# A change to a kernel

A Trainium2 kernel in raw Bass. Each change is traced through the code before it is run; then its result is given, and at the end why.

## The inputs

From the reference program:

~~~python
D_MODEL = 1024
BATCH = 1
SEQ = 256
DEPTH = 2
GRID_W = 64
HEAD_DIM = 64
EPS = 1e-6
ROPE_THETA = 10000.0
Q_BLOCK = 128
NEG_INF = -1e30
NA_HEADS = 4
NA_WIN_ROWS = 8
NA_WIN_COLS = 16
GQA_Q_HEADS = 6
GQA_KV_HEADS = 2
DIL_GROUPS = ((128, 1), (512, 4), (2048, 16))
DIL_HEADS_PER_GROUP = 2
DIL_HEADS = len(DIL_GROUPS) * DIL_HEADS_PER_GROUP
QA_W = NA_HEADS * HEAD_DIM
QB_W = GQA_Q_HEADS * HEAD_DIM
QC_W = DIL_HEADS * HEAD_DIM
KA_W = NA_HEADS * HEAD_DIM
KB_W = GQA_KV_HEADS * HEAD_DIM
KC_W = DIL_HEADS * HEAD_DIM
Q_W = QA_W + QB_W + QC_W
KV_W = KA_W + KB_W + KC_W
N_BRANCHES = 3
GATE_W = N_BRANCHES * D_MODEL
IN_W = Q_W + 2 * KV_W + GATE_W
BR_A = NA_HEADS * HEAD_DIM
BR_B = GQA_Q_HEADS * HEAD_DIM
BR_C = DIL_HEADS_PER_GROUP * HEAD_DIM
BRANCH_W = BR_A + BR_B + BR_C
FFN_DIM = 2816
N_EXPERTS = 8
TOP_K = 2
EXPERT_DIM = 3584
kernel_name = 'hybrid_gated_mixer_encoder'
_drawn_inputs = setup_inputs
def setup_inputs(seed: int = 0) -> dict:
    key = jax.random.key(seed)
    ks = jax.random.split(key, 12)
    n_dense = (DEPTH + 1) // 2
    n_moe = DEPTH // 2
    f32 = jnp.float32
    nrm = jax.random.normal
    x = nrm(ks[0], (BATCH, SEQ, D_MODEL), f32)
    norm_gains = 1.0 + 0.1 * nrm(ks[1], (DEPTH, 2, D_MODEL), f32)
    w_in = nrm(ks[2], (DEPTH, D_MODEL, IN_W), f32) * D_MODEL ** -0.5
    qk_gains = 1.0 + 0.1 * nrm(ks[3], (DEPTH, 3, 2, HEAD_DIM), f32)
    na_rpb = 0.1 * nrm(ks[4], (DEPTH, NA_HEADS, 2 * NA_WIN_ROWS - 1, 2 * NA_WIN_COLS - 1), f32)
    branch_scale = jnp.concatenate([
        jnp.full((BR_A,), BR_A ** -0.5, f32),
        jnp.full((BR_B,), BR_B ** -0.5, f32),
        jnp.full((BR_C,), BR_C ** -0.5, f32)])
    w_branch = nrm(ks[5], (DEPTH, BRANCH_W, D_MODEL), f32) * branch_scale[None, :, None]
    w_out = nrm(ks[6], (DEPTH, D_MODEL, D_MODEL), f32) * D_MODEL ** -0.5
    ffn_w_gu = nrm(ks[7], (n_dense, D_MODEL, 2 * FFN_DIM), f32) * D_MODEL ** -0.5
    ffn_w_down = nrm(ks[8], (n_dense, FFN_DIM, D_MODEL), f32) * FFN_DIM ** -0.5
    moe_router = nrm(ks[9], (n_moe, D_MODEL, N_EXPERTS), f32) * D_MODEL ** -0.5
    moe_w_gu = nrm(ks[10], (n_moe, N_EXPERTS, D_MODEL, 2 * EXPERT_DIM), f32) * D_MODEL ** -0.5
    moe_w_down = nrm(ks[11], (n_moe, N_EXPERTS, EXPERT_DIM, D_MODEL), f32) * EXPERT_DIM ** -0.5
    return {'x': x, 'norm_gains': norm_gains, 'w_in': w_in, 'qk_gains': qk_gains,
            'na_rpb': na_rpb, 'w_branch': w_branch, 'w_out': w_out,
            'ffn_w_gu': ffn_w_gu, 'ffn_w_down': ffn_w_down, 'moe_router': moe_router,
            'moe_w_gu': moe_w_gu, 'moe_w_down': moe_w_down}
def setup_inputs(seed=0):
    import zlib
    import numpy as np
    out = dict(_drawn_inputs(seed))
    spreads = {}
    factors = {}
    for name, (base, spread) in spreads.items():
        noise = np.random.default_rng([zlib.crc32(name.encode()), seed]).standard_normal(out[name].shape)
        drawn = base * np.exp(spread * noise) if base else spread * noise
        out[name] = __import__('jax').numpy.asarray(drawn.astype(out[name].dtype))
    for name, factor in factors.items():
        out[name] = (out[name] * factor).astype(out[name].dtype)
    return out
~~~

## The kernel

This version passes the check below. Parts that the changes do not touch are left out, as marked.

~~~python
from contextlib import ExitStack
import numpy as np
import concourse.bass as bass
from concourse import mybir
F32 = mybir.dt.float32
F32R = mybir.dt.float32r
I32 = mybir.dt.int32
ALU = mybir.AluOpType
ACT = mybir.ActivationFunctionType
AX_X = mybir.AxisListType.X
P = 128
SEQ, D_MODEL, DEPTH = 256, 1024, 2
BLOCKS = SEQ // P
DC = D_MODEL // P
HEAD = 64
GRID_W = 64
# ... lines 17 to 20 left out
NA_HEADS, NA_WIN_ROWS, NA_WIN_COLS = 4, 8, 16
RPB_ROWS, RPB_COLS = 2 * NA_WIN_ROWS - 1, 2 * NA_WIN_COLS - 1
GQA_Q, GQA_KV = 6, 2
GQA_REP = GQA_Q // GQA_KV
DIL_GROUPS = ((128, 1), (512, 4), (2048, 16))
DIL_PER_GROUP = 2
DIL_HEADS = len(DIL_GROUPS) * DIL_PER_GROUP
Q_HEADS = NA_HEADS + GQA_Q + DIL_HEADS
K_HEADS = NA_HEADS + GQA_KV + DIL_HEADS
QK_HEADS = Q_HEADS + K_HEADS
# ... lines 31 to 33 left out
GATE_W = 3 * D_MODEL
BRANCH_W = (NA_HEADS + GQA_Q + DIL_PER_GROUP) * HEAD
OC = BRANCH_W // P
FFN = 2816
EXPERTS, EXPERT_DIM = 8, 3584
# ... lines 39 to 41 left out
COLS = 512
QKV_TILES = 2 * QKV_W // COLS
GATE_TILES = GATE_W // 256
BRANCH_TILES = D_MODEL // 256
OUT_TILES = DC // 2
# ... lines 47 to 57 left out
C_IDENT = 0
# ... lines 59 to 68 left out
def softmax_units():
    v0 = 0
    units = []
    for c in range(DIL_PER_GROUP):
        tiles = [((NA_HEADS + GQA_Q) // 2 + g, Q_HEADS // 2 + (NA_HEADS + GQA_KV) // 2 + g, c)
                 for g in range(len(DIL_GROUPS))]
        vcols = [v0 + (NA_HEADS + GQA_KV + g * DIL_PER_GROUP + c) * HEAD for g in range(len(DIL_GROUPS))]
# ... lines 76 to 78 left out
    for j in range(GQA_REP):
        for kv in range(GQA_KV):
            units.append(([(NA_HEADS // 2 + j, (Q_HEADS + NA_HEADS) // 2, kv)],
                          [v0 + (NA_HEADS + kv) * HEAD],
                          (NA_HEADS + kv * GQA_REP + j) * HEAD, "B"))
    return units
UNITS = softmax_units()
NU = len(UNITS)
# ... lines 87 to 94 stand in the diff
        tiles += [("qkv", layer, n) for n in range(QKV_TILES)]
        tiles += [("gate", layer, n) for n in range(GATE_TILES)]
        for n in range(BRANCH_TILES):
            tiles.append(("branch", layer, n))
# ... lines 99 to 115 left out
DENSE = dense_tiles()
MOE = moe_tiles()
ND = len(DENSE)
PLACE = {t: n for n, t in enumerate(DENSE)}
WIDTH = [OC * 256 if kind == "branch" else TILE for kind, _, _ in DENSE] + [TILE] * len(MOE)
# ... lines 121 to 126 stand in the diff
    dense_loads += [0] * (MOE_RING - DENSE_RING)
    with ExitStack() as ctx:
# ... lines 129 to 134 left out
        def sem(name):
            return ctx.enter_context(nc.semaphore(name))
        bank = [ctx.enter_context(nc.psum_tensor(f"bank{i}", [P, 512], F32)) for i in range(8)]
# ... lines 138 to 160 left out
        with ExitStack() as early:
# ... lines 162 to 167 left out
            prob_area = sb("prob_area", BLOCKS * 3 * SEQ, F32, early)
# ... lines 169 to 174 left out
        raw_slot = [raw[:, :] for raw, _ in slots]
        lo_slot = [lo[:, :] for _, lo in slots]
        hi_slot = [w_hi[:, s * TILE:(s + 1) * TILE] for s in range(HI_RING)]
        v_sb = v_area[:, :].rearrange("p (b n) -> p b n", b=BLOCKS)
        gatesT = gate_area[:, :].rearrange("p (i t) -> p i t", t=SEQ)
# ... lines 180 to 186 stand in the diff
        oT = pair(b_hi, b_lo, OC * SEQ, SEQ)
        mergedT = pair(a_hi, a_lo, DC * SEQ, SEQ)
        ffn_actT = [v.rearrange("p (s j) t -> p s j t", s=2) for v in pair(a_hi, a_lo, 4 * SEQ, SEQ)]
        pickedT = pair(a_hi, a_lo, DC * SLOTS, SLOTS)
        actT = [v.rearrange("p (f j) t -> p f j t", f=2) for v in pair(b_hi, b_lo, 2 * JB * SLOTS, SLOTS)]
        qkT = qkT_area[:, :].rearrange("p (c t) -> p c t", t=SEQ)
# ... lines 193 to 195 left out
        gate_yc = [a[:, 2 * SEQ:3 * SEQ] for a in (score_area, prob_area)]
        gate_yab = [a[:, 3 * SEQ:4 * SEQ] for a in (score_area, prob_area)]
        gate_sum = [a[:, 4 * SEQ:5 * SEQ] for a in (score_area, prob_area)]
        rope_a, rope_b = prob_area[:, :], probT_area[:, :]
        probT = probT_area[:, :].rearrange("p (c t) -> p c t", t=SEQ)
# ... lines 201 to 208 left out
        rsum = exp_rsum[:, :].rearrange("p (u b) -> p u b", b=BLOCKS)
        ident = cst[:, C_IDENT:C_IDENT + P]
# ... lines 211 to 231 left out
            return route[:, i * BLOCKS * EXPERTS:(i + 1) * BLOCKS * EXPERTS].rearrange("p (b e) -> p b e", b=BLOCKS)
        lg, eq, cand, is_first, lg2, is_second, sel, gate, rank, gate_t, rank_t = [route_tile(i) for i in range(11)]
        rank_x, gate_x = [v.rearrange("p b e -> p (b e)").rearrange("p (e b) -> p e b", b=BLOCKS) for v in (rank_t, gate_t)]
        def pick_tile(i):
            return pick[:, i * BLOCKS:(i + 1) * BLOCKS]
        x_loaded, ident_loaded, gains_loaded, cst_loaded = sem("x_loaded"), sem("ident_loaded"), sem("gains_loaded"), sem("cst_loaded")
        router_loaded, router_hi_ready, router_ready = sem("router_loaded"), sem("router_hi_ready"), sem("router_ready")
        logitsT_done, logitsT_ready = sem("logitsT_done"), sem("logitsT_ready")
        qk_gain_loaded, bias_loaded = sem("qk_gain_loaded"), sem("bias_loaded")
        slot_landed = [sem(f"slot{i}_landed") for i in range(MOE_RING)]
        hi_ready = sem("hi_ready")
        lo_ready = sem("lo_ready")
        w_used = sem("w_used")
        gainT_done, gainT_ready = sem("gainT_done"), sem("gainT_ready")
        sumsq_done, rstd_ready = sem("sumsq_done"), sem("rstd_ready")
        h_ready, xT_done = sem("h_ready"), sem("xT_done")
        hT_hi_ready, hT_ready = sem("hT_hi_ready"), sem("hT_ready")
        qkv_done, square_done, ss_done, qkv_copied = sem("qkv_done"), sem("square_done"), sem("ss_done"), sem("qkv_copied")
# ... lines 250 to 263 stand in the diff
            sem("logits_done"), sem("gap_ready"), sem("gap_exp"), sem("sel_ready"), sem("rank_done"), sem("most_ready"))
        choose_ready, weigh_ready, picked_done, picked_ready = (
            sem("weigh_ready"), sem("choose_ready"), sem("picked_done"), sem("picked_ready"))
        picked_hi, act_hi = sem("picked_hi"), sem("act_hi")
        gain_row_loaded, h_scaled = sem("gain_row_loaded"), sem("h_scaled")
        banks_read = sem("banks_read")
        placeT_done, placeT_ready = sem("placeT_done"), sem("placeT_ready")
        silu_done, act_ready, actT_done, actT_ready = sem("silu_done"), sem("act_ready"), sem("actT_done"), sem("actT_ready")
        y_hi_ready, y_ready, scattered = sem("y_hi_ready"), sem("y_ready"), sem("scattered")
        dve_step = sem("dve_step")
        pool_step = sem("pool_step")
        expert_rank = sem("expert_rank")
        x_final, stored = sem("x_final"), sem("stored")
        block = ctx.enter_context(nc.Block())
        OVER = ROUNDS > 1
        def used(layer, kind, i):
            return PLACE[(kind, layer, i)] + 1
        def moe_used(item, j):
# ... lines 282 to 287 stand in the diff
            act.wait_ge(*landed)
            if free is not None:
                act.wait_ge(w_used, free)
            nc.scalar.copy(hi_slot[n % HI_RING][:, 0:WIDTH[n]], raw[:, 0:WIDTH[n]]).then_inc(hi_ready, 1)
        def split_lo(eng, n, slot, hi_count):
            eng.wait_ge(hi_ready, hi_count)
            raw, hi, lo = [v[:, 0:WIDTH[n]] for v in (raw_slot[slot], hi_slot[n % HI_RING], lo_slot[slot])]
            eng.tensor_tensor(lo, raw, hi, ALU.subtract).then_inc(lo_ready, 1)
        class Splitter:
            def __init__(self, eng, part):
                self.eng, self.part, self.next, self.next_moe = eng, part, 0, 0
            def dense(self, upto):
                for n in range(self.next, min(upto, ND)):
                    slot = n % DENSE_RING
                    if self.part == "hi":
                        split_hi(self.eng, n, (slot_landed[slot], 16 * (n // DENSE_RING + 1)), raw_slot[slot],
                                 n - HI_RING + 1 if n >= HI_RING else None)
                    else:
                        split_lo(self.eng, n, slot, n + 1)
                    self.next = n + 1
            def moe(self, item, upto):
                for j in range(self.next_moe, min(upto, MOE_TILES)):
                    n, slot = ND + j, moe_slot(j)
                    if self.part == "hi":
                        count = item * (16 * MOE_TILES // MOE_RING) + 16 * (dense_loads[slot] + j // MOE_RING + 1)
                        split_hi(self.eng, n, (slot_landed[slot], count), raw_slot[slot],
                                 item * MOE_TILES + (n - HI_RING + 1))
                    else:
                        split_lo(self.eng, n, slot, item * MOE_TILES + (n + 1))
                    self.next_moe = j + 1
                if upto >= MOE_TILES:
                    self.next_moe = 0
# ... lines 320 to 335 left out
        def _(sp):
            def source(kind, layer, n):
                def rows(w):
                    return w.rearrange("(c p) n -> p c n", p=P)
                if kind == "qkv":
                    col = n // 2 * COLS
# ... lines 342 to 344 left out
                if kind == "branch":
                    return rows(w_branch[layer])[:, :, n * 256:(n + 1) * 256]
                if kind == "out":
                    return rows(w_out[layer])[:, 2 * n:2 * n + 2, :]
                if kind == "d":
                    return rows(ffn_w_down[layer])[:, 2 * n:2 * n + 2, :]
                col = n * FFN_COLS + (FFN if kind == "u" else 0)
                return rows(ffn_w_gu[layer])[:, :, col:col + FFN_COLS]
            for b in range(BLOCKS):
                sp.dma_start(x[:, b, :], x_in[b * P:(b + 1) * P, :]).then_inc(x_loaded, 16)
            sp.dma_start(cst[:, C_IDENT:C_TRI], constants[:, C_IDENT:C_TRI]).then_inc(ident_loaded, 16)
            sp.dma_start(gain_rows[0:2 * DEPTH * DC, :], norm_gains.rearrange("l k (c p) -> (l k c) p", p=P))\
                .then_inc(gains_loaded, 16)
            for n, tile in enumerate(DENSE):
                if n == 2:
                    sp.dma_start(qk_gain[:, :], qk_gains.rearrange("l a b d -> l (a b d)")[0].partition_broadcast(P))\
                        .then_inc(qk_gain_loaded, 16)
                    sp.dma_start(attn_cst[:, :], constants[:, C_BAND:]).then_inc(cst_loaded, 16)
                    sp.dma_start(cst[:, C_TRI:], constants[:, C_TRI:C_BAND]).then_inc(cst_loaded, 16)
                    sp.dma_start(router, moe_router[0].rearrange("(c p) e -> p c e", p=P)).then_inc(router_loaded, 16)
                src = source(*tile)
                dst = raw_slot[n % DENSE_RING][:, 0:int(np.prod(src.shape[1:]))]
                if n >= DENSE_RING:
                    sp.wait_ge(w_used, n - DENSE_RING + 1)
                sp.dma_start(dst.rearrange("p (c n) -> p c n", c=src.shape[1]), src)\
                    .then_inc(slot_landed[n % DENSE_RING], 16)
            def load_tile(j, e):
# ... lines 372 to 375 left out
                else:
                    col = f * COLS + (EXPERT_DIM if kind == "u" else 0)
# ... lines 378 to 382 left out
            def load_first(before, e):
                for j in range(MOE_RING):
                    sp.wait_ge(w_used, moe_used(before, MOE_TILES - MOE_RING + j))
                    load_tile(j, e)
            def load_rest(item, e):
                for j in range(MOE_RING, MOE_TILES):
                    sp.wait_ge(w_used, moe_used(item, j - MOE_RING))
# ... lines 390 to 395 left out
            sp.wait_ge(merged_ready, DEPTH * DC)
            for j in range(MOE_RING - DENSE_RING):
                load_tile(j, 0)
            for j in range(DENSE_RING):
                sp.wait_ge(w_used, ND - DENSE_RING + j + 1)
                load_tile(MOE_RING - DENSE_RING + j, 0)
            load_round(0)
            if OVER:
                sp.wait_ge(most_ready, 1)
# ... lines 405 to 413 left out
        def _(pool):
            steps = [0]
            def own(ins):
                steps[0] += 1
                ins.then_inc(pool_step, 1)
                pool.wait_ge(pool_step, steps[0])
# ... lines 420 to 433 left out
            def norm_power(k):
                for b in range(BLOCKS):
                    col = slice(b, b + 1)
# ... lines 437 to 445 left out
            def rope_tables(layer):
                pool.wait_ge(qk_gain_loaded, 16 * (layer + 1))
                if layer == 0:
                    pool.wait_ge(cst_loaded, 2 * 16)
# ... lines 450 to 468 left out
            def bias_mask(layer):
                pool.wait_ge(bias_loaded, 16 * BLOCKS * 2 * NA_HEADS * (layer + 1))
                v = bias_sb[:, :].rearrange("p (n c) -> p n c", c=GRID_W)
                nc.gpsimd.tensor_tensor(v, v, colmask.unsqueeze(1).broadcast_to([P, v.shape[1], GRID_W]),
                                        ALU.add).then_inc(bias_ready, 1)
            for layer in range(DEPTH):
                first = PLACE[("qkv", layer, 0)]
# ... lines 476 to 488 left out
            for b in range(BLOCKS):
                nc.gpsimd.tensor_tensor(h[:, b, :], h[:, b, :], gain_row, ALU.mult).then_inc(h_scaled, 1)
        @block.scalar
        def _(act):
            for_gain = qk_gains.rearrange("l a b d -> l (a b d)")
            split = Splitter(act, "hi")
            def norm_squares(k):
                for b in range(BLOCKS):
                    if k == 0:
                        act.wait_ge(x_loaded, 16 * (b + 1))
                    if k:
                        act.wait_ge(x_ready, 4 * (k - 1) + 2 * (b + 1))
                        act.wait_ge(rstd_ready, BLOCKS * k)
                    nc.scalar.activation(h[:, b, :], x[:, b, :], ACT.Square,
                                         accum_out=sumsq[:, b:b + 1]).then_inc(sumsq_done, 1)
# ... lines 504 to 513 left out
            def qkv_out(layer):
                for i in range(QKV_TILES):
                    n, b = i // 2, i % 2
                    last_tile = used(layer, "qkv", 2 * n + 1)
# ... lines 518 to 529 left out
                    if 0 < width < COLS:
                        nc.scalar.copy(qk_sb[:, b, n * COLS:QK_W], bank[i % 4][:, 0:width])
                        nc.scalar.copy(v_sb[:, b, 0:COLS - width], bank[i % 4][:, width:]).then_inc(qkv_copied, 1)
                    elif width:
                        nc.scalar.copy(qk_sb[:, b, n * COLS:(n + 1) * COLS], bank[i % 4][:, :]).then_inc(qkv_copied, 1)
# ... lines 535 to 537 left out
            def gate_out(layer, p):
                last_tile = used(layer, "gate", p)
                split.dense(last_tile + 2)
                act.wait_ge(w_used, last_tile)
                nc.scalar.copy(gatesT[:, 2 * p:2 * p + 2, :].rearrange("p i t -> p (i t)"),
                               bank[4 + p % 2][:, :]).then_inc(gate_copied, 1)
            def exponents(layer, u):
                tiles, _, _, kind = UNITS[u]
                act.wait_ge(max_ready, NU * layer + u + 1)
# ... lines 547 to 556 left out
                last.then_inc(exp_done, 1)
            def probT_out(layer, u):
                for g in range(len(UNITS[u][0])):
                    s = SCORE_TILES.index((u, g))
                    act.wait_ge(probT_done, NS * layer + s + 1)
                    if g == 0 and NU * layer + u:
# ... lines 563 to 574 stand in the diff
                    act.wait_ge(tab_ready, layer + 1)
                    act.wait_ge(qk_ready, 4 * (layer + 1))
                    act.dma_start(qk_gain[:, :], for_gain[layer + 1].partition_broadcast(P))\
# ... lines 578 to 601 stand in the diff
                    act.dma_start(gain_row, norm_gains[layer, 1].partition_broadcast(P)).then_inc(gain_row_loaded, 16)
                norm_squares(2 * layer + 1)
# ... lines 604 to 625 left out
            def expert(item, e, more):
                def act_hi_part(f):
# ... lines 628 to 630 left out
                    nc.scalar.copy(actT[0][:, f % 2].rearrange("p j t -> p (j t)"), bank[6][:, :]).then_inc(act_hi, 1)
# ... lines 632 to 655 left out
        def _(dve):
            steps = [0]
            def own(ins):
                steps[0] += 1
                ins.then_inc(dve_step, 1)
                dve.wait_ge(dve_step, steps[0])
            def norm_apply(k):
                for b in range(BLOCKS):
                    dve.wait_ge(rstd_ready, BLOCKS * k + b + 1)
                    nc.vector.tensor_scalar(h[:, b, :], x[:, b, :], rstd[:, b:b + 1], None, ALU.mult).then_inc(h_ready, 1)
                if k == 0:
# ... lines 667 to 672 stand in the diff
                        out=hT[k % 2][1][:, c, :], in0=bank[4 + c % 4][:, c // 4 * SEQ:(c // 4 + 1) * SEQ],
                        scalar=gains[:, k, c:c + 1], in1=hT[k % 2][0][:, c, :], op0=ALU.mult, op1=ALU.subtract)
                    last.then_inc(hT_ready, 1)
            def head_sums(layer, i):
# ... lines 677 to 679 left out
                nc.vector.tensor_reduce(ss[:, b, 8 * n:8 * n + heads],
                                        square[i % 2][:, 0:heads * HEAD].rearrange("p (h d) -> p h d", d=HEAD),
                                        AX_X, ALU.add).then_inc(ss_done, 1)
# ... lines 683 to 702 left out
            def qk_norm_rope(layer, qk, splits_to):
                dve.wait_ge(head_rstd_ready, 2 * layer + qk + 1)
                dve.wait_ge(qkv_copied, QKV_TILES * layer + 4 * (qk + 1))
                if qk == 0:
                    dve.wait_ge(tab_ready, layer + 1)
                lo = 0 if qk == 0 else Q_HEADS
                na, nb, ncc = NA_HEADS, (GQA_Q if qk == 0 else GQA_KV), DIL_HEADS
                for b in range(BLOCKS):
                    if b:
                        split.dense(splits_to)
                    v = qk_sb[:, b, lo * HEAD:(lo + na + nb + ncc) * HEAD].rearrange("p (h d) -> p h d", d=HEAD)
                    own(nc.vector.tensor_tensor(v, v, hr[:, b, lo:lo + na + nb + ncc].unsqueeze(2)
                                                .broadcast_to([P, na + nb + ncc, HEAD]), ALU.mult))
                    nc.vector.tensor_tensor(v[:, 0:na, :], v[:, 0:na, :],
                                            qkg[:, 0, qk, :].unsqueeze(1).broadcast_to([P, na, HEAD]), ALU.mult)
                    own(rotate(v[:, na:na + nb, :], v[:, na:na + nb, :], qk, 2, b))
                    rotate(v[:, na + nb:, :], v[:, na + nb:, :], 2 + qk, 1, b).then_inc(qk_ready, 1)
                    dve.wait_ge(qk_ready, 4 * layer + 2 * qk + b + 1)
            def masked_scores(layer, u):
                tiles, _, _, kind = UNITS[u]
                n = len(tiles) * SEQ
                if kind != "B":
                    if NU * layer + u:
                        dve.wait_ge(exp_done, NU * layer + u)
# ... lines 727 to 749 left out
                else:
                    s = SCORE_TILES.index((u, 0))
                    dve.wait_ge(score_done, NS * layer + s + 1)
# ... lines 753 to 770 stand in the diff
                    dve.wait_ge(w_used, used(layer, "branch", m // 2))
                dve.wait_ge(sigmoid_done, k + 1)
                if m >= 2:
                    dve.wait_ge(merged_ready, k - 1)
                ab, c, s = bank[4 + 2 * (m % 2)], bank[5 + 2 * (m % 2)], m % 2
                nc.vector.tensor_tensor(gate_y[s], ab[:, :].rearrange("p (b t) -> p b t", b=2),
                                        gatesT[:, m:2 * DC:DC, :], ALU.mult)
# ... lines 778 to 786 stand in the diff
                nc.vector.tensor_copy(router_hi[:, :], router_sb[:, :]).then_inc(router_hi_ready, 1)
                dve.wait_ge(router_hi_ready, 1)
                nc.vector.tensor_tensor(router_lo[:, :], router_sb[:, :], router_hi[:, :], ALU.subtract).then_inc(router_ready, 1)
            def add_residual(k, last_tile):
                for i in range(4):
# ... lines 792 to 795 left out
                    v = x[:, i // 2, (i % 2) * 512:(i % 2 + 1) * 512]
                    nc.vector.tensor_tensor(v, v, bank[i][:, :], ALU.add).then_inc(x_ready, 1)
# ... lines 798 to 830 stand in the diff
                norm_apply(2 * layer + 1)
                if layer % 2 == 0:
                    for s in range(FFN_STEPS):
                        up_tile = used(layer // 2, "u", s)
# ... lines 835 to 840 left out
                        if s >= 2:
                            dve.wait_ge(w_used, used(layer // 2, "d", s - 2))
                        hi, lo = [v[:, s % 2].rearrange("p j t -> p (j t)") for v in ffn_actT]
                        own(nc.vector.tensor_copy(hi, ffn_act[s % 2]))
                        nc.vector.tensor_tensor(lo, ffn_act[s % 2], hi, ALU.subtract).then_inc(ffn_act_ready, 1)
# ... lines 846 to 851 left out
            def greatest(logits, value, index, onehot):
                own(nc.vector.tensor_reduce(value, logits, AX_X, ALU.max))
                own(nc.vector.tensor_tensor(eq, logits, spread(value), ALU.is_ge))
                own(nc.vector.scalar_tensor_tensor(out=cand, in0=eq, scalar=-float(EXPERTS),
                                                   in1=iota8.unsqueeze(1).broadcast_to([P, BLOCKS, EXPERTS]),
# ... lines 857 to 862 stand in the diff
            own(nc.vector.tensor_copy(lg, bank[0][:, SEQ:SEQ + BLOCKS * EXPERTS].rearrange("p (b e) -> p b e", b=BLOCKS)))
            greatest(lg, v0, i0, is_first)
            own(nc.vector.scalar_tensor_tensor(out=lg2, in0=is_first, scalar=-3e38, in1=lg, op0=ALU.mult, op1=ALU.add))
# ... lines 866 to 872 stand in the diff
            own(nc.vector.tensor_tensor(w1, ex, w0, ALU.mult))
            own(nc.vector.tensor_tensor(is_first, is_first, spread(w0), ALU.mult))
            own(nc.vector.tensor_tensor(is_second, is_second, spread(w1), ALU.mult))
            own(nc.vector.tensor_tensor(gate, is_first, is_second, ALU.add))
# ... lines 877 to 879 left out
            nc.vector.tensor_copy(gate_x, gate.rearrange("p b e -> p e b")).then_inc(banks_read, 4)
# ... lines 881 to 888 left out
            def weigh_tokens(item, e):
                dve.wait_ge(choose_ready, item + 1)
                nc.vector.tensor_tensor(weigh, choose, over_slots(gate_x[:, e, :]), ALU.mult).then_inc(weigh_ready, 1)
            def picked_lo_part(item):
                for g in range(2):
                    hi, lo = [v[:, 4 * g:4 * g + 4, :].rearrange("p c t -> p (c t)") for v in pickedT]
                    dve.wait_ge(picked_hi, item * 2 + (g + 1))
                    nc.vector.tensor_tensor(lo, bank[4 + g][:, :], hi, ALU.subtract).then_inc(picked_ready, 1)
# ... lines 897 to 902 left out
            def expert(item, e, more):
                def act_product(f):
# ... lines 905 to 908 left out
                    nc.vector.tensor_tensor(moe_act[f % 2], moe_act[f % 2], bank[3][:, :], ALU.mult).then_inc(act_ready, 1)
                def act_split(f):
# ... lines 911 to 914 left out
                    nc.vector.tensor_tensor(lo, bank[6][:, :], hi, ALU.subtract).then_inc(actT_ready, 1)
                def add_rows(first, end):
                    for i in range(first, end):
                        dve.wait_ge(scattered, item * 4 + (i + 1))
                        v = x[:, i // 2, (i % 2) * 512:(i % 2 + 1) * 512]
                        nc.vector.tensor_tensor(v, v, bank[SCATTER_BANKS[i]][:, :], ALU.add).then_inc(banks_read, 1)
# ... lines 921 to 938 left out
                for g in range(2):
                    col = slice(g * 512, (g + 1) * 512)
# ... lines 941 to 949 left out
            def next_round(r):
                nc.vector.tensor_scalar(rank_t, rank_t, -float(SLOTS), None, ALU.add).then_inc(expert_rank, 1)
# ... lines 952 to 955 left out
        def _(pe):
# ... lines 957 to 971 left out
            def norm_transposes(k):
                if k == 0:
                    pe.wait_ge(ident_loaded, 16)
                    pe.wait_ge(gains_loaded, 16)
                    rows = 2 * DEPTH * DC
                    nc.tensor.transpose(bank[0][:, 0:rows], gain_rows[0:rows, :], ident[0:rows, 0:rows]).then_inc(gainT_done, 1)
# ... lines 978 to 984 left out
            def project(out_ap, lhs, rhs, n):
                for c in range(n):
                    last = nc.tensor.matmul(out_ap, lhs(c), rhs(c), start=(c == 0), stop=(c == n - 1))
                return last
            def scores(layer, u):
                for g, (qc, kc, half) in enumerate(UNITS[u][0]):
                    s = SCORE_TILES.index((u, g))
                    if s >= 3:
                        pu, pg = SCORE_TILES[s - 3]
                        if UNITS[pu][3] == "B":
                            pe.wait_ge(exp_done, NU * layer + pu + 1)
                        else:
                            pe.wait_ge(score_masked, len(MASKED_TILES) * layer + MASKED_TILES.index(s - 3) + 1)
                    rows = slice(half * HEAD, (half + 1) * HEAD)
                    for b in range(BLOCKS):
                        last = nc.tensor.matmul(bank[s % 3][:, b * SEQ:(b + 1) * SEQ], qkT[rows, qc, b * P:(b + 1) * P],
                                                qkT[rows, kc, :], start=True, stop=True)
                    last.then_inc(score_done, 1)
# ... lines 1003 to 1009 stand in the diff
                        pe.wait_ge(probT_ready, NS * layer + s - 1)
                    for kc in range(2):
                        for b in range(BLOCKS):
                            col = b * n + g * SEQ + kc * P
                            last = nc.tensor.transpose(bank[6 + s % 2][:, kc * SEQ + b * P:kc * SEQ + (b + 1) * P],
                                                       prob_area[:, col:col + P], ident)
                    last.then_inc(probT_done, 1)
            def values(layer, u):
# ... lines 1018 to 1029 stand in the diff
                    for half in range(2):
                        w = dense_tile("qkv", layer, 2 * n + half, 4)
                        for b in range(BLOCKS):
# ... lines 1033 to 1035 left out
                            for c in range(4):
                                rows = 4 * half + c
                                tok = slice(b * P, (b + 1) * P)
                                if n == 0 and b == 0:
                                    pe.wait_ge(hT_ready, DC * 2 * layer + rows + 1)
# ... lines 1041 to 1046 left out
                def gates(i):
                    p, j = i // 2, i % 2
                    if j == 0:
                        gate_w[0] = dense_tile("gate", layer, p, DC)
                        if p >= 2:
                            pe.wait_ge(gate_copied, GATE_PAIRS * layer + p - 1)
                    w = gate_w[0]
                    for c in range(DC):
                        last = product(bank[4 + p % 2][:, j * SEQ:(j + 1) * SEQ],
                                       (w[0][:, c, j * P:(j + 1) * P], w[1][:, c, j * P:(j + 1) * P]),
                                       (x_hi[:, c, :], x_lo[:, c, :]), c == 0, c == DC - 1)
                    if j:
# ... lines 1059 to 1099 stand in the diff
                    for j in range(2):
                        m = 2 * n + j
                        if m >= 2:
                            pe.wait_ge(y_read, DC * layer + m - 1)
# ... lines 1104 to 1108 left out
                        last.then_inc(w_used if j else y_done, 1)
                def project_out(n):
                    w = dense_tile("out", layer, n, 2)
                    pe.wait_ge(merged_ready, DC * layer + 2 * n + 2)
# ... lines 1113 to 1118 left out
            def rows_product(actT, w, chunks, first, last):
                for i in range(4):
                    tok, col = slice(i // 2 * P, (i // 2 + 1) * P), slice(i % 2 * 512, (i % 2 + 1) * 512)
# ... lines 1122 to 1187 left out
            def expert(item, e, more):
                def up(kind, f):
                    for half in range(2):
# ... lines 1191 to 1200 left out
                        for c in range(4):
                            rows = 4 * half + c
# ... lines 1203 to 1254 left out
def constant_table():
# ... lines 1256 to 1276 left out
    for b in range(BLOCKS):
        pos = b * P + p
        row, col, line = angles(pos // GRID_W, HEAD // 2), angles(pos % GRID_W, HEAD // 2), angles(pos, HEAD)
# ... lines 1280 to 1306 left out
~~~

## The check

Each version is built for the chip and then run in the instruction-level simulator with its race detector on. The run must end, and the outputs must be finite and agree with the reference within bounds. A version can fail by a data race, a semaphore race, a deadlock, NaN or inf, wrong values, a read of memory that it has not written, or a refusal by the build. The simulator fills memory that was never written with NaN and refuses most reads of bytes that still belong to an earlier tile. The race detector takes semaphore waits and drains, with what follows from them, as order. Queue order serves between TensorE's matmuls and transposes, except in the row-tile case below; on another engine it does not order a compute instruction's write after an earlier compute instruction's read, whatever the distance. It also counts as data races, when nothing orders them, two engines on one PSUM bank and 32-partition quadrant, reads included; two matmuls from different row tiles of one tiling mode into one bank and quadrant; and two Pool instructions in which different Q7 cores both read or both write the same 16 partitions, the cores being counted from each operand's start partition. A wait on an engine's compute instruction covers its earlier compute instructions. Most reads of SBUF or PSUM bytes last written under another tensor's name are refused, padding included.

## Change 1, to the kernel above

~~~diff
--- before.py
+++ after.py
@@ -87,8 +87,11 @@
 SCORE_TILES = [(u, g) for u, unit in enumerate(UNITS) for g in range(len(unit[0]))]
 NS = len(SCORE_TILES)
 MASKED_TILES = [i for i, (u, g) in enumerate(SCORE_TILES) if UNITS[u][3] != "B"]
+QKT_PAIRS = QK_HEADS // 4
 GATE_PAIRS = GATE_W // (2 * P)
 EARLY_PAIRS = 2
+GATE_CHUNKS = [3, 3, 2, 2, 2] + [1] * (NU + 1 - 5)
+GATE_AT = [range(2 * EARLY_PAIRS + sum(GATE_CHUNKS[:u]), 2 * EARLY_PAIRS + sum(GATE_CHUNKS[:u + 1])) for u in range(NU + 1)]
 def dense_tiles():
     tiles = []
     for layer in range(DEPTH):
@@ -121,6 +124,7 @@
 MOE_PLACE = {t: j for j, t in enumerate(MOE)}
 def build(nc, x_in, norm_gains, w_in, qk_gains, na_rpb, w_branch, w_out, ffn_w_gu, ffn_w_down,
           moe_router, moe_w_gu, moe_w_down, constants, out):
+    assert GATE_AT[-1].stop == 2 * GATE_PAIRS
     assert ND % HI_RING == 0 and MOE_TILES % HI_RING == 0 and MOE_TILES % MOE_RING == 0 and MOE_TILES % 2 == 0
     slot_order = list(range(DENSE_RING, MOE_RING)) + [(ND + j) % DENSE_RING for j in range(DENSE_RING)]
     dense_loads = [len([n for n in range(ND) if n % DENSE_RING == s]) for s in range(DENSE_RING)]
@@ -180,7 +184,6 @@
         qk_sb = gate_area[:, 3 * DC * SEQ - BLOCKS * QK_W:].rearrange("p (b n) -> p b n", b=BLOCKS)
         x = x_sb[:, :].rearrange("p (b n) -> p b n", b=BLOCKS)
         h = h_sb[:, :].rearrange("p (b n) -> p b n", b=BLOCKS)
-        o = h
         def pair(hi, lo, n, inner):
             return [v[:, 0:n].rearrange("p (c t) -> p c t", t=inner) for v in (hi, lo)]
         hT = [pair(a_hi, a_lo, DC * SEQ, SEQ), pair(b_hi, b_lo, DC * SEQ, SEQ)]
@@ -250,14 +253,15 @@
         head_rstd_ready = sem("head_rstd_ready")
         tab_ready, bias_ready = sem("tab_ready"), sem("bias_ready")
         qk_ready = sem("qk_ready")
-        qkT_done, qkT_ready = sem("qkT_done"), sem("qkT_ready")
+        qkT_done = sem("qkT_done")
+        qkT_ready = [sem("qkT_even_ready"), sem("qkT_odd_ready")]
         gate_copied = sem("gate_copied")
         score_done, score_masked = sem("score_done"), sem("score_masked")
         max_ready, exp_done = sem("max_ready"), sem("exp_done")
         probT_done, probT_ready = sem("probT_done"), sem("probT_ready")
-        pv_done, rsum_ready, o_ready = sem("pv_done"), sem("rsum_ready"), sem("o_ready")
-        oT_done, oT_hi_ready, oT_ready = sem("oT_done"), sem("oT_hi_ready"), sem("oT_ready")
-        sigmoid_done, y_done, y_read, merged_ready = sem("sigmoid_done"), sem("y_done"), sem("y_read"), sem("merged_ready")
+        prob_ready, pv_done, oT_hi_ready, oT_ready = sem("prob_ready"), sem("pv_done"), sem("oT_hi_ready"), sem("oT_ready")
+        sigmoid_done, y_done, y_read = sem("sigmoid_done"), sem("y_done"), sem("y_read")
+        merged_sum, merged_hi_ready, merged_ready = sem("merged_sum"), sem("merged_hi_ready"), sem("merged_ready")
         residual_done, x_ready = sem("residual_done"), sem("x_ready")
         ffn_silu_done, ffn_act_ready = sem("ffn_silu_done"), sem("ffn_act_ready")
         logits_done, gap_ready, gap_exp, sel_ready, rank_done, most_ready = (
@@ -282,6 +286,9 @@
             return item * MOE_TILES + (ND + j + 1)
         def ffn_bank(s, g):
             return bank[g] if s == 0 else bank[4 + 2 * (s % 2) + g]
+        def o_place(u):
+            col = UNITS[u][2]
+            return slice(col % P, col % P + HEAD), col // P
         def moe_slot(j):
             return slot_order[j % MOE_RING]
         def split_hi(act, n, landed, raw, free):
@@ -563,12 +570,22 @@
                         act.wait_ge(pv_done, NU * layer + u)
                     nc.scalar.copy(probT[:, 2 * g:2 * g + 2, :].rearrange("p c t -> p (c t)"),
                                    bank[6 + s % 2][:, :]).then_inc(probT_ready, 1)
+            def oT_hi_part(layer, u):
+                rows, chunk = o_place(u)
+                act.wait_ge(pv_done, NU * layer + u + 1)
+                nc.scalar.copy(oT[0][rows, chunk, :], bank[3][rows, 0:SEQ]).then_inc(oT_hi_ready, 1)
             def sigmoid(layer, m):
                 v = gatesT[:, m:3 * DC:DC, :]
                 nc.scalar.activation(v, v, ACT.Sigmoid).then_inc(sigmoid_done, 1)
+            def merged_hi_part(layer, m):
+                act.wait_ge(merged_sum, DC * layer + m + 1)
+                nc.scalar.copy(mergedT[0][:, m, :], gate_sum[m % 2]).then_inc(merged_hi_ready, 1)
             for layer in range(DEPTH):
-                split.dense(PLACE[("qkv", layer, 0)] + 2)
+                if layer:
+                    split.dense(PLACE[("qkv", layer, 0)] + 2)
                 norm_squares(2 * layer)
+                if layer == 0:
+                    split.dense(1)
                 hT_hi(2 * layer)
                 qkv_out(layer)
                 if layer + 1 < DEPTH:
@@ -578,24 +595,32 @@
                         .then_inc(qk_gain_loaded, 16)
                 for p in range(EARLY_PAIRS):
                     gate_out(layer, p)
+                for g in range(1, QKT_PAIRS, 2):
+                    act.wait_ge(qkT_done, QKT_PAIRS * layer + g + 1)
+                    nc.scalar.copy(qkT[:, 2 * g:2 * g + 2, :].rearrange("p c t -> p (c t)"),
+                                   bank[6 + g % 2][:, :]).then_inc(qkT_ready[1], 1)
                 for u in range(NU + 1):
                     if u:
                         probT_out(layer, u - 1)
                     if u < NU:
                         exponents(layer, u)
-                    if EARLY_PAIRS + u < GATE_PAIRS:
-                        gate_out(layer, EARLY_PAIRS + u)
+                    split.dense(used(layer, "gate", GATE_AT[u][-1] // 2) + 2)
+                    if u:
+                        oT_hi_part(layer, u - 1)
+                    for i in GATE_AT[u]:
+                        if i % 2:
+                            gate_out(layer, i // 2)
                 act.wait_ge(gate_copied, GATE_PAIRS * (layer + 1))
                 for m in range(2):
                     sigmoid(layer, m)
-                for g in range(OC // 2):
-                    act.wait_ge(oT_done, OC // 2 * layer + g + 1)
-                    nc.scalar.copy(oT[0][:, 2 * g:2 * g + 2, :].rearrange("p c t -> p (c t)"),
-                                   bank[6 + g % 2][:, :]).then_inc(oT_hi_ready, 1)
                 for m in range(2, DC):
                     if m % 2 == 0:
                         split.dense(used(layer, "branch", m // 2 - 1) + 2)
                     sigmoid(layer, m)
+                    merged_hi_part(layer, m - 2)
+                split.dense(used(layer, "out", OUT_TILES - 1))
+                for m in range(DC - 2, DC):
+                    merged_hi_part(layer, m)
                 split.dense(used(layer, "out", OUT_TILES - 1) + 2)
                 if layer == DEPTH - 1:
                     act.wait_ge(merged_ready, DEPTH * DC)
@@ -667,6 +692,7 @@
                     dve.wait_ge(gainT_done, 1)
                     nc.vector.tensor_copy(gainT[:, :], bank[0][:, 0:2 * DEPTH * DC]).then_inc(gainT_ready, 1)
                     dve.wait_ge(gainT_ready, 1)
+                    split.dense(1)
                 for c in range(DC):
                     dve.wait_ge(hT_hi_ready, DC * k + c + 1)
                     last = nc.vector.scalar_tensor_tensor(
@@ -753,18 +779,21 @@
                     own(nc.vector.tensor_reduce(nmax[:, u, :], bank[s % 3][:, :].rearrange("p (b k) -> p b k", b=BLOCKS),
                                                 AX_X, ALU.max, negate=True))
                     nc.vector.tensor_scalar(nmax[:, u, :], nmax[:, u, :], SCALE, None, ALU.mult).then_inc(max_ready, 1)
-            def attention_out(layer, u):
+            def normalise(layer, u):
+                n = len(UNITS[u][0]) * SEQ
                 dve.wait_ge(exp_done, NU * layer + u + 1)
                 own(nc.vector.reciprocal(rsum[:, u, :], esum[:, u, :]))
-                dve.wait_ge(pv_done, NU * layer + u + 1)
-                col = UNITS[u][2]
                 for b in range(BLOCKS):
-                    last = nc.vector.tensor_scalar(o[:, b, col:col + HEAD], bank[3][:, b * HEAD:(b + 1) * HEAD],
-                                                   rsum[:, u, b:b + 1], None, ALU.mult)
-                last.then_inc(o_ready, 1)
+                    v = prob_area[:, b * n:(b + 1) * n]
+                    last = nc.vector.tensor_scalar(v, v, rsum[:, u, b:b + 1], None, ALU.mult)
+                last.then_inc(prob_ready, 1)
+            def oT_lo_part(layer, u):
+                rows, chunk = o_place(u)
+                dve.wait_ge(oT_hi_ready, NU * layer + u + 1)
+                nc.vector.tensor_tensor(oT[1][rows, chunk, :], bank[3][rows, 0:SEQ], oT[0][rows, chunk, :],
+                                        ALU.subtract).then_inc(oT_ready, 1)
             def merge(layer, m):
                 k = DC * layer + m
-                split.dense(used(layer, "branch", m // 2) + 2)
                 if m % 2 == 0:
                     dve.wait_ge(y_done, DC // 2 * layer + m // 2 + 1)
                 else:
@@ -778,9 +807,10 @@
                 nc.vector.tensor_tensor(gate_yc[s], c[:, 0:SEQ], gatesT[:, 2 * DC + m, :], ALU.mult).then_inc(y_read, 1)
                 dve.wait_ge(y_read, k + 1)
                 own(nc.vector.tensor_tensor(gate_yab[s], gate_y[s][:, 0, :], gate_y[s][:, 1, :], ALU.add))
-                own(nc.vector.tensor_tensor(gate_sum[s], gate_yab[s], gate_yc[s], ALU.add))
-                own(nc.vector.tensor_copy(mergedT[0][:, m, :], gate_sum[s]))
-                nc.vector.tensor_tensor(mergedT[1][:, m, :], gate_sum[s], mergedT[0][:, m, :], ALU.subtract)\
+                nc.vector.tensor_tensor(gate_sum[s], gate_yab[s], gate_yc[s], ALU.add).then_inc(merged_sum, 1)
+            def merged_lo_part(layer, m):
+                dve.wait_ge(merged_hi_ready, DC * layer + m + 1)
+                nc.vector.tensor_tensor(mergedT[1][:, m, :], gate_sum[m % 2], mergedT[0][:, m, :], ALU.subtract)\
                     .then_inc(merged_ready, 1)
             def split_router():
                 dve.wait_ge(router_loaded, 16)
@@ -798,33 +828,34 @@
             split = Splitter(dve, "lo")
             for layer in range(DEPTH):
                 first = PLACE[("qkv", layer, 0)]
-                split.dense(first + 2)
+                if layer:
+                    split.dense(first + 2)
                 norm_apply(2 * layer)
                 for i in range(8):
                     split.dense(used(layer, "qkv", i // 2 * 2 + 1) + 2)
                     head_sums(layer, i)
                     if i == 5:
-                        qk_norm_rope(layer, 0, used(layer, "qkv", 6) + 1)
+                        qk_norm_rope(layer, 0, used(layer, "qkv", 7) + 1)
                 split.dense(used(layer, "qkv", QKV_TILES - 1) + 2)
                 qk_norm_rope(layer, 1, used(layer, "gate", 0) + 1)
-                split.dense(used(layer, "gate", EARLY_PAIRS - 1) + 2)
-                for g in range(QK_HEADS // 4):
-                    dve.wait_ge(qkT_done, QK_HEADS // 4 * layer + g + 1)
+                split.dense(used(layer, "gate", EARLY_PAIRS - 1))
+                for g in range(0, QKT_PAIRS, 2):
+                    dve.wait_ge(qkT_done, QKT_PAIRS * layer + g + 1)
                     nc.vector.tensor_copy(qkT[:, 2 * g:2 * g + 2, :].rearrange("p c t -> p (c t)"),
-                                          bank[6 + g % 2][:, :]).then_inc(qkT_ready, 1)
+                                          bank[6 + g % 2][:, :]).then_inc(qkT_ready[0], 1)
                 for u in range(NU + 1):
                     if u < NU:
                         masked_scores(layer, u)
+                        normalise(layer, u)
+                    split.dense(used(layer, "gate", GATE_AT[u][-1] // 2) + 2)
                     if u:
-                        attention_out(layer, u - 1)
-                    split.dense(min(used(layer, "gate", 0) + EARLY_PAIRS + u, used(layer, "gate", GATE_TILES - 1)) + 2)
-                for g in range(OC // 2):
-                    dve.wait_ge(oT_hi_ready, OC // 2 * layer + g + 1)
-                    nc.vector.tensor_tensor(oT[1][:, 2 * g:2 * g + 2, :].rearrange("p c t -> p (c t)"), bank[6 + g % 2][:, :],
-                                            oT[0][:, 2 * g:2 * g + 2, :].rearrange("p c t -> p (c t)"),
-                                            ALU.subtract).then_inc(oT_ready, 1)
-                for m in range(DC):
+                        oT_lo_part(layer, u - 1)
+                for m in range(0, DC, 2):
+                    split.dense(used(layer, "branch", m // 2) + 2)
                     merge(layer, m)
+                    merge(layer, m + 1)
+                    merged_lo_part(layer, m)
+                    merged_lo_part(layer, m + 1)
                 last_tile = used(layer, "out", OUT_TILES - 1)
                 split.dense(last_tile + 2)
                 add_residual(2 * layer, last_tile)
@@ -857,6 +888,7 @@
                                                    op0=ALU.mult, op1=ALU.add))
                 own(nc.vector.tensor_reduce(index, cand, AX_X, ALU.min))
                 own(nc.vector.tensor_tensor(onehot, cand, spread(index), ALU.is_equal))
+            split.moe(0, 1)
             dve.wait_ge(logitsT_done, 1)
             nc.vector.tensor_copy(logitsT, bank[0][0:EXPERTS, 0:SEQ]).then_inc(logitsT_ready, 1)
             dve.wait_ge(logits_done, 1)
@@ -866,7 +898,6 @@
             greatest(lg2, v1, i1, is_second)
             nc.vector.tensor_tensor(gap, v1, v0, ALU.subtract).then_inc(gap_ready, 1)
             nc.vector.tensor_tensor(sel, is_first, is_second, ALU.add).then_inc(sel_ready, 1)
-            split.moe(0, 2)
             dve.wait_ge(gap_exp, 1)
             own(nc.vector.tensor_scalar(den, ex, 1.0, None, ALU.add))
             own(nc.vector.reciprocal(w0, den))
@@ -1003,7 +1034,7 @@
             def prob_transposes(layer, u):
                 tiles = UNITS[u][0]
                 n = len(tiles) * SEQ
-                pe.wait_ge(exp_done, NU * layer + u + 1)
+                pe.wait_ge(prob_ready, NU * layer + u + 1)
                 for g in range(len(tiles)):
                     s = SCORE_TILES.index((u, g))
                     if s >= 2:
@@ -1018,12 +1049,11 @@
                 vcols = UNITS[u][1]
                 pe.wait_ge(probT_ready, NS * layer + SCORE_TILES.index((u, len(vcols) - 1)) + 1)
                 if NU * layer + u:
-                    pe.wait_ge(o_ready, NU * layer + u)
-                for b in range(BLOCKS):
-                    last = project(bank[3][:, b * HEAD:(b + 1) * HEAD],
-                                   lambda c: probT[:, c, b * P:(b + 1) * P],
-                                   lambda c: v_sb[:, c % 2, vcols[c // 2]:vcols[c // 2] + HEAD], 2 * len(vcols))
-                last.then_inc(pv_done, 1)
+                    pe.wait_ge(oT_ready, NU * layer + u)
+                rows, _ = o_place(u)
+                project(bank[3][rows, 0:SEQ],
+                        lambda c: v_sb[:, c % 2, vcols[c // 2]:vcols[c // 2] + HEAD],
+                        lambda c: probT[:, c, :], 2 * len(vcols)).then_inc(pv_done, 1)
             def attention(layer):
                 x_hi, x_lo = hT[0]
                 for n in range(QKV_TILES // 2):
@@ -1059,41 +1089,32 @@
                         last.then_inc(w_used, 1)
                 for i in range(2 * EARLY_PAIRS):
                     gates(i)
-                for g in range(QK_HEADS // 4):
+                copied = [(QKT_PAIRS + 1) // 2 * layer, QKT_PAIRS // 2 * layer]
+                for g in range(QKT_PAIRS):
                     if g == 0:
                         pe.wait_ge(qk_ready, 4 * layer + 4)
                     if g >= 2:
-                        pe.wait_ge(qkT_ready, QK_HEADS // 4 * layer + g - 1)
+                        pe.wait_ge(qkT_ready[g % 2], copied[g % 2] + g // 2)
                     for c in range(2):
                         for b in range(BLOCKS):
                             last = nc.tensor.transpose(bank[6 + g % 2][:, c * SEQ + b * P:c * SEQ + (b + 1) * P],
                                                        qk_sb[:, b, (2 * g + c) * P:(2 * g + c + 1) * P], ident)
                     last.then_inc(qkT_done, 1)
-                pe.wait_ge(qkT_ready, QK_HEADS // 4 * (layer + 1))
+                pe.wait_ge(qkT_ready[0], (QKT_PAIRS + 1) // 2 * (layer + 1))
+                pe.wait_ge(qkT_ready[1], QKT_PAIRS // 2 * (layer + 1))
                 pe.wait_ge(qkv_copied, QKV_TILES * (layer + 1))
                 for u in range(NU + 1):
-                    pair = EARLY_PAIRS + u
                     if u:
                         prob_transposes(layer, u - 1)
                     if u < NU:
                         scores(layer, u)
-                    if pair < GATE_PAIRS:
-                        gates(2 * pair)
+                    gates(GATE_AT[u][0])
                     if u:
                         values(layer, u - 1)
-                    if pair < GATE_PAIRS:
-                        gates(2 * pair + 1)
-                pe.wait_ge(o_ready, NU * (layer + 1))
+                    for i in GATE_AT[u][1:]:
+                        gates(i)
                 pe.wait_ge(gate_copied, GATE_PAIRS * (layer + 1))
-                for g in range(OC // 2):
-                    if g >= 2:
-                        pe.wait_ge(oT_ready, OC // 2 * layer + g - 1)
-                    for c in range(2):
-                        for b in range(BLOCKS):
-                            last = nc.tensor.transpose(bank[6 + g % 2][:, c * SEQ + b * P:c * SEQ + (b + 1) * P],
-                                                       o[:, b, (2 * g + c) * P:(2 * g + c + 1) * P], ident)
-                    last.then_inc(oT_done, 1)
-                pe.wait_ge(oT_ready, OC // 2 * (layer + 1))
+                pe.wait_ge(oT_ready, NU * (layer + 1))
                 chunks = ((0, 2), (2, 5), (5, 6))
                 def branch(n):
                     w = dense_tile("branch", layer, n, OC)
~~~

### Trace

1. The hunks, in order.
- Constants: `QKT_PAIRS`, `GATE_CHUNKS`, `GATE_AT`, and an assert.
- `o = h` goes.
- `qkT_ready` becomes two semaphores; `o_ready`, `rsum_ready` and `oT_done` go; `prob_ready`, `merged_sum` and `merged_hi_ready` come. `o_place` is new.
- ACT: `oT_hi_part` (bank 3 to `oT[0]`), `merged_hi_part`, odd qkT copies from bank 7, new gate and split order.
- DVE: `split.dense(1)` in `norm_apply(0)`, `normalise` in place on `prob_area`, `oT_lo_part`, merges in pairs, even qkT copies, `split.moe(0, 1)` earlier.
- PE: waits `prob_ready`, `values` with operands swapped, gates by `GATE_AT`, no o transposes.

2. Constants. Q_HEADS is 16, K_HEADS 12, so QKT_PAIRS is 7. The units are 2 dilated, 4 NA (lines left out) and 6 GQA, so NU = 12 and NS = 16. GATE_CHUNKS sums to 12 + 8 = 20; 4 + 20 = 24 = 2 * GATE_PAIRS, so the assert holds. GATE_AT is 4-6, 7-9, 10-11, 12-13, 14-15, then 16 to 23 singly. None is empty, so `[0]` and `[-1]` are legal.

3. qkT. Even g (0, 2, 4, 6) is copied by DVE, odd (1, 3, 5) by ACT. PE at g=2 waits even >= 1, g=3 odd >= 1, g=6 even >= 3: each is the copy of g-2, the bank's last reader. Layer 1 bases are 4 and 3. Final waits are 4 and 3, then 8 and 6. Each semaphore has one incrementing engine. Banks 6 and 7 are free before `prob_transposes`.

4. `normalise`. Exponents lie at `b * n`, the same layout as PE's `col = b * n + g * SEQ + kc * P`; n is 768 or 256. It waits `exp_done` u+1, and the reciprocal is under `own`. PE waits `prob_ready`. Could ACT write unit u+1 over `prob_area` while PE reads it? `probT_out(layer, u)` comes first on ACT and waits `probT_done` for each tile, which follows `prob_ready`. Both readers are covered.

5. `values`. `lhsT` is v [128 keys, 64], `rhs` is probT [128 keys, 256 queries]; the result is [64, 256], which is oT itself. Columns `c = 2g + kc` pair `v_sb[:, c % 2]` with `vcols[c // 2]`, as before. Output rows are 0:64 or 64:128; 256 fp32 is 1 KiB of bank 3. The Trainium skill's TensorE page lets an output start at partition 0/32/64/96, that start being the column tile, and K is the full 128, so row tiles do not differ. `start` clears only the written quadrants, and only one group is open. The area dtypes are in lines left out; both operands were already matmul operands.

6. `o_place`: columns 640 and 704 give chunk 5, rows 0 and 64; the other ten heads fill chunks 0 to 4. All 12 half-chunks of `oT` are written before PE's `oT_ready` 12. ACT and DVE keep equal input and output partitions. DVE has one PSUM input.

7. Bank 3 order: PE pv_done -> ACT copy -> `oT_hi_ready` -> DVE subtract -> `oT_ready` -> PE. ACT and DVE do not overlap. At layer 0, u=0 PE has waited for all `qkv_copied`. The b pair also holds `hT[1]`; at layer 1 its FFN readers on PE precede pv_done, which ACT awaits. The gates read `hT[0]`, in the a pair, so early oT writes do not hit them.

8. `gate_area`: `qk_sb` starts at 6144 - 3584 = 2560, the start of pair 5. ACT copies pair 5 at u=2, after the `probT_done` of unit 1, later on PE than all qkT transposes. Disjoint in time.

9. Hi ring and deadlock. HI_RING is left out; ND is 60 + 33 = 93 and MOE_TILES 42 by count, so 3 is the natural divisor. ACT's split through `used + 1` then needs the tile before the named pair consumed. u=0: pair 3 named, gates(5) needed; PE runs it after scores(0). u=1: pair 4, gates(7), placed before values(0). u=2: pair 5, gates(9). u=7: pair 9, gates(17) from u=6. u=12: pair 11, gates(21) from u=10. None depends on a later ACT step.

10. Bank reuse by gates: gates(8) needs pair 2 copied (ACT u=0); gates(10) pair 3 (ACT u=1); gates(12) pair 4 (ACT u=1). gates(4) needs lo of gate 2, while DVE now stops at gate 1 before the loop; DVE splits it after `normalise(0)`, which needs only scores(0), issued before gates(4). This also closes.

11. values(u) waits `oT_ready` u, made by DVE in step u by `oT_lo_part(u-1)`, after ACT's copy of values(u-1). PE has issued values(u-1) in its own step u. No loop.

12. Merge. DVE: merge(0), merge(1), lo(0), lo(1). ACT: sigmoid(2), hi(0), sigmoid(3), hi(1). merge(2) needs sigmoid 3 and `merged_ready` 1, already made. gate_sum[m%2] is overwritten at m+2 only after `merged_ready` k-1, which follows ACT's read and DVE's own. `gate_yab` is covered by the same later DVE instruction. ACT's write to `mergedT[0]` (a pair) follows its wait for all gate copies.

13. Before hi(6) ACT splits through out 3. The printed lines do not settle whether out tiles follow the branches or interleave. In sequence, out 3 needs out 0 consumed, which needs `merged_ready` 2 and branch 3; branch 3 needs `y_read` 6, from merge(5). Interleaved (b0 b1 o0 b2 o1 b3 o2 o3), it needs o1, hence `merged_ready` 4. hi(0) to hi(5) are already done. DVE's split before merge(6) reaches out 1, or out 3 interleaved, and ACT supplies both. Neither order cycles.

14. Banks 4-7 for branches: gate copies are awaited, and probT copies precede pv_done. Bank 0-2 readers precede `prob_ready`, bank 3's precede `oT_ready`. DVE writes `gate_*` into `prob_area` after `oT_hi_ready` 12, behind the last PE transpose. The late MoE loads wait for the full `merged_ready`, which now follows ACT's reads too.

15. Start-up. ACT splits tile 0 after the squares and before `hT_hi(0)`; DVE splits it after gainT. ACT's split needs only the landed DMA. DVE's `split` is assigned before the call. At i=5 the rope now asks for tile 8; ACT's i=6 needs squares freed by `ss_done`, already produced by head_sums(4). ACT's split lines there are left out, but DVE's existing request for used + 2 at each i implies the same lead.

16. `split.moe(0, 1)` now precedes the logits wait. ACT's MoE split is left out. The old split of two tiles stood before the wait on `gap_exp`, so ACT's copies had to come independently of that; whether they precede ACT's part of the logits is unseen. Nothing printed makes them depend on `logitsT_ready`.

17. Weighing. No printed line yields a race, a stale read or a cycle. The riskiest new access is the write of bank 3 at partitions 64:128 with ACT and DVE reading it, closed by `pe.wait_ge(oT_ready, NU * layer + u)`. The remaining risk is a deadlock through unseen split positions. The forecast is that it will pass.

Verdict before the run: it passes the check (chance of passing: 82 in 100).

### Result

The version failed with a semaphore race.

~~~text
SemaphoreRace: Activation (I-1261) waits for semaphore $100 x_loaded >= 16, which can be met by SP (I-52) (incremented it to 16) and also by SP (I-53) (incremented it to 32): on hardware the wait may pass after either.
~~~

## Trying a fix

SP starts one load per block of `x`, I-52 and I-53, each adding 16 to `x_loaded`, with no wait between them. In `norm_squares(0)`, ACT's I-1261 waits for 16 at b = 0. Either load can supply engine completions towards that count, so passing it does not prove that block 0 has landed. Before the change `split.dense(PLACE[("qkv", layer, 0)] + 2)` stood ahead of the squares; its `slot_landed` waits, on loads queued behind both blocks, likely put both increments before I-1261. Moving it under `if layer:` removed that order. The wait must count both increments, or each block needs its own semaphore. Counting both changes one line, disturbs no unseen use of `x_loaded`, and leaves the squares ahead of the weight split.

~~~diff
--- before.py
+++ after.py
@@ -503,5 +503,5 @@
                 for b in range(BLOCKS):
                     if k == 0:
-                        act.wait_ge(x_loaded, 16 * (b + 1))
+                        act.wait_ge(x_loaded, 16 * BLOCKS)
                     if k:
                         act.wait_ge(x_ready, 4 * (k - 1) + 2 * (b + 1))
~~~

The two loads add 32 in all, which is `16 * BLOCKS`, so no increment is left for the wait to mistake, and it can always be met. The wait at b = 1 merely repeats it. Block 0's squares now wait for block 1 as well, but still not for a weight tile. No semaphore or memory is added. The remaining risk is a second fault that this early refusal hid, in the new split positions or in left-out lines. Chance of passing: 80 in 100.

The patched version passed the check.

The pass confirms the full-count wait; the patched version was not run on a chip. It cures the fault but adds more order than needed: block 0's squares give up overlapping block 1's load, which a semaphore per block would keep. "The wait must count both increments, or each block needs its own semaphore" is too narrow: the earlier kernel passed with neither, its split standing first. No second place to mend shows.

## Why change 1 failed

A count shared by DMAs in flight with no order between them proves a landing only at its full total. The Trainium skill's DMA page says so: engines finish independently, and increments from a later DMA can fill the count of an earlier one. The kernel before the change passed with this same wait, and all that the change took from before it on ACT is the split; so in the check the split's waits on weight loads queued later had kept the squares in order. A chip would be exposed (not run): `ACT.Square` could read partly stale `x[:, 0, :]`.

The trace in hindsight. Step 15 went wrong. It noted that "ACT splits tile 0 after the squares" and tested only what the moved split itself needs: "ACT's split needs only the landed DMA." It assumed that moving the split later takes nothing from the squares, and did not list the waits that had stood before them.

The printed code showed them. In `Splitter.dense`, each tile passes `(slot_landed[slot], 16 * (n // DENSE_RING + 1))` to `split_hi`, which runs `act.wait_ge(*landed)`. The patched version leaves the split where the change put it and makes the squares' own wait sufficient.

Step 17's "No printed line yields a race, a stale read or a cycle" is false as well: `act.wait_ge(x_loaded, 16 * (b + 1))` and the two loads that it waits on are printed. The step named bank 3 and deadlock as the risks and left DMA counters out.

To carry over. When a change moves or removes a wait, recheck each following wait for a partial count on a semaphore that several in-flight DMAs share. An increment that such a wait does not count is safe if it is ordered after the wait or after the increments that the wait counts. Otherwise wait for the full total, give each DMA in flight its own semaphore, or restore an order.
